# A change to a kernel

A Trainium2 kernel in raw Bass. Each change is traced through the code before it is run; then its result is given, and at the end why.

## The inputs

From the reference program:

~~~python
D_MODEL = 1024
BATCH = 1
SEQ = 512
DEPTH = 2
CHUNK = 64
N_META = 16
BLOCK_Q = 128
EPS = 1e-6
SB_HEADS = 8
SB_HEAD_DIM = D_MODEL // 16
SB_WIDTH = SB_HEADS * SB_HEAD_DIM
CONV_CH = D_MODEL // 2
CONV_K = 3
IN_COLS = 3 * SB_WIDTH + 3 * CONV_CH
POOL_WINDOWS = (2, 4, 8, 16)
POOL_CH = D_MODEL // len(POOL_WINDOWS)
PEER_HEADS = 8
PEER_NKEYS = 128
PEER_N = PEER_NKEYS * PEER_NKEYS
PEER_TOPK = 16
PEER_HALF = 128
PEER_TOKEN_BLOCK = 128
N_EVEN = (DEPTH + 1) // 2
N_ODD = DEPTH // 2
kernel_name = 'hybrid_stickbreak_conv_pool_peer_encoder'
_drawn_inputs = setup_inputs
def setup_inputs(seed: int = 0) -> dict:
    key = jax.random.key(seed)
    ks = jax.random.split(key, 16)
    f32 = jnp.float32
    nrm = lambda k, shape, scale: jax.random.normal(k, shape, f32) * scale
    gain = lambda k, shape: 1.0 + 0.02 * jax.random.normal(k, shape, f32)
    return {
        'x': nrm(ks[0], (BATCH, SEQ, D_MODEL), 1.0),
        'meta_tokens': nrm(ks[1], (N_META, D_MODEL), 1.0),
        'even_norm_g': gain(ks[2], (N_EVEN, D_MODEL)),
        'even_w_in': nrm(ks[3], (N_EVEN, D_MODEL, IN_COLS), D_MODEL ** -0.5),
        'even_q_norm_g': gain(ks[4], (N_EVEN, SB_HEAD_DIM)),
        'even_k_norm_g': gain(ks[5], (N_EVEN, SB_HEAD_DIM)),
        'even_conv_w': nrm(ks[6], (N_EVEN, CONV_K, CONV_CH), CONV_K ** -0.5),
        'even_w_out': nrm(ks[7], (N_EVEN, SB_WIDTH + CONV_CH, D_MODEL), (SB_WIDTH + CONV_CH) ** -0.5),
        'odd_norm_g': gain(ks[8], (N_ODD, D_MODEL)),
        'odd_pool_w': nrm(ks[9], (N_ODD, len(POOL_WINDOWS), POOL_CH, POOL_CH), POOL_CH ** -0.5),
        'odd_pool_scale': gain(ks[10], (N_ODD, D_MODEL)),
        'ffn_norm_g': gain(ks[11], (DEPTH, D_MODEL)),
        'peer_w_query': nrm(ks[12], (DEPTH, D_MODEL, PEER_HEADS * 2 * PEER_HALF), D_MODEL ** -0.5),
        'peer_sub_keys': nrm(ks[13], (DEPTH, 2, PEER_HEADS, PEER_NKEYS, PEER_HALF), PEER_HALF ** -0.5),
        'peer_u': nrm(ks[14], (DEPTH, PEER_N, D_MODEL), D_MODEL ** -0.5),
        'peer_v': nrm(ks[15], (DEPTH, PEER_N, D_MODEL), PEER_HEADS ** -0.5),
    }
def setup_inputs(seed=0):
    import zlib
    import numpy as np
    out = dict(_drawn_inputs(seed))
    spreads = {}
    factors = {'even_q_norm_g': 4.287,
     'even_k_norm_g': 3.897,
     'odd_norm_g': 10.816,
     'odd_pool_scale': 10.066,
     'ffn_norm_g': 2.998}
    for name, (base, spread) in spreads.items():
        noise = np.random.default_rng([zlib.crc32(name.encode()), seed]).standard_normal(out[name].shape)
        drawn = base * np.exp(spread * noise) if base else spread * noise
        out[name] = __import__('jax').numpy.asarray(drawn.astype(out[name].dtype))
    for name, factor in factors.items():
        out[name] = (out[name] * factor).astype(out[name].dtype)
    return out
~~~

## The kernel

This version passes the check below. Parts that the changes do not touch are left out, as marked.

~~~python
import itertools
import numpy as np
import concourse.bass as bass
from concourse import mybir
from contextlib import ExitStack
F32 = mybir.dt.float32
BF16 = mybir.dt.bfloat16
U32 = mybir.dt.uint32
ALU = mybir.AluOpType
ACT = mybir.ActivationFunctionType
AX = mybir.AxisListType
P = 128
# ... lines 13 to 16 left out
XT = SEQ // P
TILES = XT + 1
HEADS = 8
DH = 64
# ... lines 21 to 26 left out
CHUNK = 16
TILE_CHUNKS = P // CHUNK
PAIRS = TILE_CHUNKS // 2
TILE_ROWS = TILE_CHUNKS * CHUNK
QUAD = 4
QUADS = CHUNK // QUAD
W_SLOTS = 8
BLOCK = 32
BLOCKS = P // BLOCK
RUN = CHUNK // 2
RUNS = TILE_ROWS // RUN
# ... lines 38 to 42 left out
GELU_A = 2 * 0.7978845608028654
GELU_B = GELU_A * 0.044715
class Steps:
    def __init__(self, eng, sem, base=0):
        self.eng, self.sem, self.base, self.n = eng, sem, base, 0
    def did(self, ins):
        ins.then_inc(self.sem, 1)
        self.n += 1
    def settle(self):
        self.eng.wait_ge(self.sem, self.base + self.n)
def wait(eng, sem, value):
    if not (isinstance(value, int) and value <= 0):
        eng.wait_ge(sem, value)
# ... lines 56 to 61 left out
ORDER = ([n % GROUPS_EARLY for n in range(EARLY_ROWS)] +
         [(GROUPS_EARLY + n) % RING for n in range(2 * XT * TILE_ROWS - EARLY_TILE_ROWS)])
class Place:
    def __init__(self, j, i):
        self.row = i if j is None else CHUNK + TILE_ROWS * j + i
        self.group = ORDER[self.row]
        before = [n for n in range(self.row) if ORDER[n] == self.group]
        self.uses = len(before)
        self.side = self.uses % 2
        self.dotted = before[-1] + 1 if self.uses > 0 else None
        self.summed = before[-2] + 1 if self.uses > 1 else None
# ... lines 73 to 80 left out
def program(nc, x, x_T, x_cat, meta_tokens, mixer_small, even_w_in, even_w_out, odd_norm_g, odd_pool_w, odd_pool_scale, ffn_norm_g, peer_w_query,
# ... lines 82 to 84 left out
    with ctx:
# ... lines 86 to 170 left out
        dot = [sb(f"dot{i}", [P, CHUNK]) for i in range(2)]
        weight = [sb(f"weight{i}", [P, CHUNK]) for i in range(2)]
        ga = sb("ga", [P, QUAD])
        ge = sb("ge", [P, QUAD])
        gx = sb("gx", [P, QUAD])
# ... lines 176 to 267 left out
        s_mgate = sem("meta_gates_copied")
# ... lines 269 to 285 left out
        s_dot = sem("token_dotted")
        s_gelu = sem("gelu_step")
        s_garg = sem("gelu_argument_ready")
        s_gact = sem("gelu_exponential_step")
        s_gexp = sem("gelu_exponential_ready")
        s_weight = sem("expert_weights_ready")
        s_wcol = sem("weight_column_ready")
        s_acc = sem("slot_summed")
        s_fill = sem("token_rows_repeated")
        s_gtab = sem("gate_table_ready")
        s_gate_u = sem("gates_staged")
        s_yadd = sem("tile_added")
        s_out = sem("output_stored")
        Z_AT = {3: (0, 0, 144), XT: (0, 144, 16), 2: (0, 160, 272), 1: (1, 0, 400), 0: (2, 0, 512)}
        Z_HEAD = (1, 400, 16)
        SEGMENTS = [(0, 432), (1, 416), (2, 512)]
        def z_cols(t, b):
            bank, at, n = Z_AT[b]
            return t[:, bank, at:at + n]
        def z_head(t):
            bank, at, n = Z_HEAD
            return t[:, bank, at:at + n]
        def out_cols(b):
            return slice(0 if b == 0 else P * b - META, SEQ)
        NEWTON = 4
# ... lines 311 to 317 stand in the diff
            steps.did(nc.vector.tensor_scalar(a, total, 1.0 / n, EPS, ALU.mult, ALU.add))
            steps.did(nc.vector.tensor_tensor(b, guess, guess, ALU.mult))
            steps.settle()
            steps.did(nc.vector.tensor_tensor(b, b, a, ALU.mult))
            steps.settle()
            steps.did(nc.vector.tensor_scalar(b, b, -0.5, 1.5, ALU.mult, ALU.add))
            steps.settle()
            nc.vector.tensor_tensor(result, guess, b, ALU.mult).then_inc(last, 1)
        META_ROWS = hres[0:META, XT, :]
        def x_row(b):
            at = b % 2 * 2
            return (sp[0], sp[1], wts)[b // 2][0:rows_of(b), at:at + 2, :].rearrange("p a n -> p (a n)")
        def win_loads(g):
            return 16 * ((g + 1) // 2)
        def mixer_sync(sp_):
            turned = x_T.rearrange("(k p) n -> p k n", p=P)
            w_in = even_w_in[0].rearrange("(k p) n -> p k n", p=P)
            for q in range(4):
                sp_.dma_start(hT[:, 2 * q:2 * q + 2, :], turned[:, 2 * q:2 * q + 2, :]).then_inc(s_x_T[q], 16)
                if q == 0:
                    sp_.dma_start(small[:, :], mixer_small[:, :]).then_inc(s_small, 16)
# ... lines 339 to 358 left out
        def wq_sync(sp_, layer, k0, k1):
# ... lines 360 to 367 left out
            elif k0 == 0:
# ... lines 369 to 391 left out
        def mixer_constants(pool):
            c = Steps(pool, s_const)
# ... lines 394 to 408 left out
            c.settle()
# ... lines 410 to 423 left out
        def expert_constants(pool):
# ... lines 425 to 428 left out
            c = Steps(pool, s_setup)
# ... lines 430 to 433 left out
            c.settle()
# ... lines 435 to 441 left out
            for i in range(P // META):
                c.settle()
# ... lines 444 to 448 left out
            c.settle()
# ... lines 450 to 454 left out
        def late_constants(pool):
            pool.wait_ge(s_proj, 2 * XT)
            c = Steps(pool, s_late)
            c.did(nc.gpsimd.memset(prev[:, :], 0.0))
            assert c.n == CLEARED
        def band_of_window(pool, g):
            w = WINDOWS[g]
            c = Steps(pool, s_late, CLEARED + BAND_STEPS * g)
            c.did(nc.gpsimd.memset(band[:, g, :], 1.0 / w))
            c.did(nc.gpsimd.memset(band_prev[:, g, :], 1.0 / w))
            c.settle()
# ... lines 466 to 469 left out
            c.settle()
            c.did(nc.gpsimd.affine_select(out=band[:, g, :], in_=band[:, g, :], compare_op=ALU.is_ge, fill=0.0,
                                          base=w - 1, pattern=[[-1, P]], channel_multiplier=1))
            c.settle()
# ... lines 474 to 485 left out
        def mixer_tensor(pe):
# ... lines 487 to 551 left out
            def add(dst, lhsT, rhs):
                return nc.tensor.matmul(dst, lhsT, rhs, start=False, stop=True, skip_group_check=True)
            def subtract_later(h, par, segment):
                pe.wait_ge(s_sp, 3 * h + segment + 1)
                zs = psum[:, 4 * par:4 * par + 3, :]
                if segment == 0:
                    last4 = sp[par][0:META, Z_AT[XT][0], Z_AT[XT][1]:Z_AT[XT][1] + META]
                    add(z_cols(zs, XT), neg_tri[0:META, :], last4)
                    add(z_cols(zs, XT), ident_b[:, :], neg[:, 0:META])
                    add(z_cols(zs, 3), neg_tri[:, :], z_cols(sp[par], 3))
                    add(z_cols(zs, 3)[:, P:], neg_rest[0:META, :], last4)
                    add(z_cols(zs, 3)[:, 0:P], ident_b[:, :], neg[:, :])
                if segment == 1:
                    add(z_head(zs), neg_tri[:, :], z_head(sp[par]))
                    add(z_head(zs), ident_b[:, :], neg[:, 0:META])
                b = 2 - segment
                cut = P if b else P - META
                add(z_cols(zs, b), neg_tri[:, :], z_cols(sp[par], b))
                add(z_cols(zs, b)[:, cut:], neg_rest[:, :], z_cols(sp[par], b + 1))
                add(z_cols(zs, b)[:, 0:cut], ident_b[:, :], neg[:, P - cut:]).then_inc(s_S, 1)
            def attend(h, par):
                pe.wait_ge(s_v_in, h + 1)
                for segment, blocks in enumerate(((3, XT, 2), (1,), (0,))):
                    pe.wait_ge(s_w, 3 * h + segment + 1)
                    for b in blocks:
                        rows = rows_of(b)
                        last = nc.tensor.matmul(psum[0:DH, 4 * par, out_cols(b)], vs[par][0:rows, b, :],
                                                z_cols(wts, b)[0:rows, :], start=(b == 3), stop=True, skip_group_check=True)
# ... lines 580 to 629 left out
        PROJECTED = [XT] + list(range(XT))
# ... lines 631 to 633 left out
        def project_tensor(pe, i):
# ... lines 635 to 637 left out
            if i >= 4:
                pe.wait_ge(s_mix, BANK_FREE[i])
                pe.wait_ge(s_read, 1)
                wait(pe, s_q, 1 if i == 5 else 0)
# ... lines 642 to 658 left out
        def add_projected(dve, i):
# ... lines 660 to 663 left out
            nc.vector.tensor_tensor(v, v, psum[0:rows_of(t), i % 4, :], ALU.add).then_inc(s_mix, 1)
# ... lines 665 to 668 left out
        def mixer_scalar(act):
            nc.scalar.preload_act_table_set("natural_log_exp_and_others")
            act.wait_ge(s_const, MIXER_CONSTANTS)
            a = Steps(act, s_act)
# ... lines 673 to 680 left out
            a.did(nc.scalar.activation(rstd[:, :], ss[:, :], ACT.Ln, scale=1.0 / D, bias=eps_col[:, :]))
            a.settle()
            nc.scalar.activation(rstd[:, :], rstd[:, :], ACT.Exp, scale=-0.5).then_inc(s_guess, 1)
            act.wait_ge(s_rstd, 1)
            for b in range(TILES):
                n = rows_of(b)
                nc.scalar.activation(diagonal(b), ident[0:n, 0:n], ACT.Copy, scale=rstd[0:n, b:b + 1]).then_inc(s_diag, 1)
            for g in range(3):
                for t in range(TILES):
# ... lines 690 to 692 left out
                    if t == XT:
                        act.wait_ge(s_qkv_m, 3 * g + 3)
                        for c in range(4):
                            nc.scalar.activation(qkv[0:n, t, g, P * c:P * c + P], psum[32 * c:32 * c + META, 4 + i % 4, 0:P],
                                                 ACT.Copy, scale=rstd[0:n, t:t + 1]).then_inc(s_qkv_mc if c < 3 else s_qkv, 1)
                        continue
                    nc.scalar.activation(qkv[0:n, t, g, :], psum[0:n, 4 + i % 4, :], ACT.Copy,
                                         scale=rstd[0:n, t:t + 1]).then_inc(s_qkv, 1)
            act.wait_ge(s_ssqk, TILES)
            a.did(nc.scalar.activation(rqk[:, :, :], ssqk[:, :, :], ACT.Ln, scale=1.0 / DH, bias=eps_col[:, :]))
            a.settle()
            nc.scalar.activation(rqk[:, :, :], rqk[:, :, :], ACT.Exp, scale=-0.5).then_inc(s_rqk0, 1)
# ... lines 705 to 708 left out
            def copy_qk(h, par):
                act.wait_ge(s_qkT_ps, h + 1)
                for i, (dst, gain) in enumerate(((qT[par], qg8), (kT[par], kg))):
                    bank = 4 * par + 2 * i
                    nc.scalar.activation(dst[:, 0:SEQ], psum[0:DH, bank, :], ACT.Copy, scale=gain[:, 0:1]).then_inc(s_qkT, 1)
                    nc.scalar.activation(dst[:, SEQ:SEQ + META], psum[0:DH, bank + 1, 0:META], ACT.Copy,
                                         scale=gain[:, 0:1]).then_inc(s_qkT, 1)
            LOG_STEPS = ((ACT.Abs, 0, 0), (ACT.Abs, 1, 0), (ACT.Exp, 0, 1), (ACT.Abs, 2, 0), (ACT.Exp, 1, 2), (ACT.Ln, 0, 3),
                         (ACT.Exp, 2, 4), (ACT.Ln, 1, 5), (ACT.Ln, 2, 7))
            def log_terms(h, par, first, end):
                if first == 0:
                    act.wait_ge(s_z, h + 1)
                for func, segment, after in LOG_STEPS[first:end]:
# ... lines 722 to 728 left out
                    nc.scalar.activation(dst, src, func, scale=-1.0 if func == ACT.Exp else 1.0,
                                         bias=1.0 if func == ACT.Ln else 0.0).then_inc(s_log, 1)
            def weights(h, par, segment):
                act.wait_ge(s_S, 3 * h + segment + 1)
                bank, n = SEGMENTS[segment]
                nc.scalar.activation(wts[:, bank, 0:n], psum[:, bank + 4 * par, 0:n], ACT.Exp).then_inc(s_w, 1)
            def copy_out(h, par, block):
                act.wait_ge(s_av, h + 1)
                rows = slice(DH * par, DH * par + DH)
                nc.scalar.copy(catT[rows, block, META:META + SEQ], psum[0:DH, 4 * par, :]).then_inc(s_att, 1)
                nc.scalar.copy(catT[rows, block, 0:META], psum[0:DH, 4 * par + 1, 0:META]).then_inc(s_att, 1)
            def head(h, par, block, more=True, take=True):
                weights(h, par, 0)
                if more:
                    copy_qk(h + 1, 1 - par)
                weights(h, par, 1)
                if more:
                    log_terms(h + 1, 1 - par, 0, 6)
                weights(h, par, 2)
# ... lines 748 to 763 left out
        def mixer_vector(dve):
            d = Steps(dve, s_dve)
            dve.wait_ge(s_small, SMALL)
            for k in range(KD):
                dve.wait_ge(s_x_T[k // 2], 16)
                nc.vector.tensor_scalar(hT[:, k, :], hT[:, k, :], even_g[:, k:k + 1], None, ALU.mult).then_inc(s_hT, 1)
# ... lines 770 to 772 left out
            d.did(nc.vector.tensor_scalar(qg8[:, :], qg[:, :], DH ** -0.5, None, ALU.mult))
            for t in range(TILES):
# ... lines 775 to 781 left out
                d.did(nc.vector.tensor_tensor(xn[0:n, t % 2, :], qk, qk, ALU.mult))
                d.settle()
                nc.vector.tensor_reduce(ssqk[0:n, t, :], xn[0:n, t % 2, :].rearrange("p (h c) -> p h c", c=DH), AX.X,
                                        ALU.add).then_inc(s_ssqk, 1)
# ... lines 786 to 788 left out
            def convolve(m):
# ... lines 790 to 792 left out
                for half in range(2):
                    c = slice(2 + HALF * half, 2 + HALF * half + HALF)
                    nc.vector.tensor_tensor(cin[:, c], cin[:, c], psum[:, 4 + 2 * (m % 2) + half, 0:HALF], ALU.mult).then_inc(s_fm_u, 1)
# ... lines 796 to 799 left out
                d.did(nc.vector.tensor_scalar(conv_y[:, :], cin[:, 0:n], conv_w[:, 0, m:m + 1], None, ALU.mult))
                d.settle()
                for i in (1, 2):
                    d.did(nc.vector.scalar_tensor_tensor(out=conv_y[:, :], in0=cin[:, i:i + n], scalar=conv_w[:, i, m:m + 1],
                                                         in1=conv_y[:, :], op0=ALU.mult, op1=ALU.add))
                    d.settle()
                nc.vector.tensor_tensor(catT[:, 4 + m, :], conv_y[:, :], gate_b[:, m, :], ALU.mult).then_inc(s_conv, 1)
            dve.wait_ge(s_rqk, 1)
            HEAD_STEPS = 9
            def scale_qk(h, par):
                if not (isinstance(h, int) and h < 2):
                    dve.wait_ge(s_qkT_ps, h - 1)
                for i, dst in enumerate((qs[par], ks[par])):
                    scale = rqk[:, :, bass.ds(h + HEADS * i, 1)].to_broadcast([P, TILES, DH])
                    nc.vector.tensor_tensor(dst[:, :, :], qkv[:, :, i, bass.ts(h, DH)], scale, ALU.mult).then_inc(s_qk_in, 1)
            def softplus(h, par):
                s = Steps(dve, s_soft, HEAD_STEPS * h)
                t = sp[par]
                for segment, logs in enumerate((6, 8, 9)):
                    bank, n = SEGMENTS[segment]
                    dve.wait_ge(s_log, 9 * h + logs)
                    s.did(nc.vector.scalar_tensor_tensor(out=t[:, bank, 0:n], in0=psum[:, bank + 4 * par, 0:n], scalar=0.0,
                                                         in1=t[:, bank, 0:n], op0=ALU.max, op1=ALU.add))
                    s.settle()
                    if segment == 0:
                        last4 = z_cols(t, XT)[0:META, :]
                        s.did(nc.vector.tensor_tensor(last4, last4, causal[0:META, 0:META], ALU.mult))
                        v = z_cols(t, 3)[:, 0:P]
                        s.did(nc.vector.tensor_tensor(v, v, causal[:, :], ALU.mult))
                    if segment == 1:
                        v = z_head(t)
                        nc.vector.tensor_tensor(v, v, causal[:, 0:META], ALU.mult)
# ... lines 832 to 834 left out
                    s.did(nc.vector.tensor_tensor(v, v, causal[:, P - cut:], ALU.mult))
                    if segment:
                        dve.wait_ge(s_sp, 3 * h + segment)
                    else:
                        s.settle()
                        v = z_cols(t, 3)[0:META, P:]
                        s.did(nc.vector.tensor_tensor(v, v, last4, ALU.add))
                        s.settle()
                    v = z_cols(t, b)[:, cut:]
                    nc.vector.tensor_tensor(v, v, z_cols(t, b + 1), ALU.add).then_inc(s_sp, 1)
                assert s.n == HEAD_STEPS
            def rstd_rows():
                dve.wait_ge(s_ssqk, TILES)
                dve.wait_ge(s_rrow_ps, 1)
                nc.vector.tensor_scalar(r_row[:, 0:SEQ], psum[:, 0, :], -1.0, None, ALU.mult).then_inc(s_rrow, 1)
                nc.vector.tensor_scalar(r_row[:, SEQ:], psum[:, 1, 0:META], -1.0, None, ALU.mult).then_inc(s_rrow, 1)
                dve.wait_ge(s_rrow, 2)
                nc.vector.tensor_tensor(r2_row, r_row, r_row, ALU.mult).then_inc(s_rrow, 1)
                dve.wait_ge(s_rrow, 3)
            def take_gates(i):
                dve.wait_ge(s_fm_ps, i + 1)
                dst = gate_b[:, i, :] if i < 4 else conv_in[:, i - 4, 2:2 + META + SEQ]
                for half in range(2):
                    c = slice(HALF * half, HALF * half + HALF)
                    nc.vector.tensor_tensor(dst[:, c], psum[:, 4 + 2 * (i % 2) + half, 0:HALF], (r_row if i < 4 else r2_row)[:, c],
                                            ALU.mult).then_inc(s_fm_a, 1)
# ... lines 861 to 879 left out
        def norm_scalar(act, job, n, src):
            wait(act, s_hb, job)
# ... lines 882 to 886 left out
            nc.scalar.activation(rstd[0:n, 0:1], ss[0:n, 0:1], ACT.Ln, scale=1.0 / D, bias=eps_col[0:n, :]).then_inc(s_hsq, 1)
            act.wait_ge(s_hsq, 2 * job + 2)
            nc.scalar.activation(rstd[0:n, 0:1], rstd[0:n, 0:1], ACT.Exp, scale=-0.5).then_inc(s_hguess, 1)
# ... lines 890 to 894 left out
        def norm_vector(dve, job, n, src, layer):
            dve.wait_ge(s_hguess, job + 1)
            newton(dve, Steps(dve, s_hnewton, (NEWTON + 1) * job), rstd[0:n, 0:1], ss[0:n, 0:1], D, rstd[0:n, 0:1], s_hnewton)
# ... lines 898 to 900 left out
            nc.vector.scalar_tensor_tensor(out=hb_of(job)[0:n, :], in0=src, scalar=rstd[0:n, 0:1], in1=ffn_g[0:n, :],
                                           op0=ALU.mult, op1=ALU.mult).then_inc(s_hb, 1)
            dve.wait_ge(s_hb, job + 1)
        def hb_free(dve, job):
            wait(dve, s_hbT_ps, job)
            if job == 1:
                dve.wait_ge(s_hd, 1)
            elif job == 2:
                dve.wait_ge(s_proj, 2 * XT)
            elif job == 3:
                dve.wait_ge(s_psq, 1)
                dve.wait_ge(s_hf, 1)
            elif job > 3:
# ... lines 914 to 920 left out
        def fill_tensor(pe, f):
            job, b = f // RUNS + 1, f % BLOCKS
            pe.wait_ge(s_hb, job + 1)
            if f:
                pe.wait_ge(s_dot, CHUNK + RUN * (f - 1))
# ... lines 926 to 933 left out
        def start_tensor(pe, job, n, layer):
# ... lines 935 to 939 left out
            elif not isinstance(job, int) or job > 2:
                pe.wait_ge(s_routed, first_piece(job) + 1)
            wait(pe, s_hbT, 2 * job)
            wait(pe, s_qT, first_piece(job))
# ... lines 944 to 993 left out
        def meta_select_tensor(pe, table, dst, done):
            for e in range(2):
                last = nc.tensor.matmul(dst, sel[:, e, :], table[:, TOPK * e:TOPK * e + TOPK], start=(e == 0), stop=(e == 1))
            last.then_inc(done, 1)
        def meta_indices_vector(dve):
            dve.wait_ge(s_midx, 1)
            nc.vector.tensor_scalar(idxT[:, cols(0)], META_IDX, 0.0, None, ALU.add).then_inc(s_idx, 1)
        def meta_gates_vector(dve):
            dve.wait_ge(s_gateT, 1)
            nc.vector.tensor_copy(gateT[:, cols(0)], META_GATE).then_inc(s_mgate, 1)
# ... lines 1004 to 1022 left out
        def topk_stages(dve, piece, s, n, meta=False):
            c = Steps(dve, s_topk, TOPK_STEPS * piece)
            e = Steps(dve, s_onehot, 8 * piece)
# ... lines 1026 to 1032 left out
            def best8(vals, src):
                c.settle()
# ... lines 1035 to 1037 left out
            def numbers8(vals, idx, src, dst, done=None):
                c.settle()
# ... lines 1040 to 1042 left out
                for i in range(len(src)):
                    ins = nc.vector.match_replace(dst[i], vals[r, i, 0:8], src[i], -3e38)
                    if done is not None and i == len(src) - 1:
                        ins.then_inc(done, 1)
                    else:
                        c.did(ins)
            def next8(vals, dst):
                c.settle()
# ... lines 1051 to 1053 left out
            def next_numbers8(vals, idx, dst):
                c.settle()
# ... lines 1056 to 1068 left out
            def sums():
                c.settle()
                v = sv[r, :, :].rearrange("p (h a) k -> p h a k", a=2)
                for h in range(2):
                    c.did(nc.vector.tensor_tensor(cand4[:, h], v[:, h, 0, :].unsqueeze(2).to_broadcast([n, TOPK, TOPK]),
                                                  v[:, h, 1, :].unsqueeze(1).to_broadcast([n, TOPK, TOPK]), ALU.add))
                nc.vector.tensor_copy(sif[r, :, :], si[r, :, :]).then_inc(s_routed_in, 1)
            def split_places():
                c.settle()
# ... lines 1078 to 1080 left out
                c.settle()
# ... lines 1082 to 1085 left out
            def look_up():
                e.settle()
                dve.wait_ge(s_routed_in, piece + 1)
                for a_, hot in ((0, cand4), (1, work4)):
                    for h in range(2):
                        e.did(nc.vector.tensor_tensor(hot[:, h], hot[:, h],
                                                      sif[r, 2 * h + a_, :].unsqueeze(1).to_broadcast([n, TOPK, TOPK]), ALU.mult))
            def add_up():
                e.settle()
                nc.vector.tensor_reduce(ia[r, :, :], cand4, AX.X, ALU.add)
                c.did(nc.vector.tensor_reduce(ib[r, :, :], work4, AX.X, ALU.add))
            def number():
                c.settle()
                nc.vector.scalar_tensor_tensor(out=top_i[r, bass.ts(s, 2 * TOPK)], in0=ia[r, :, :].rearrange("p a b -> p (a b)"),
                                               scalar=float(NKEYS), in1=ib[r, :, :].rearrange("p a b -> p (a b)"),
                                               op0=ALU.mult, op1=ALU.add).then_inc(s_routed, 1)
                dve.wait_ge(s_routed, piece + 2)
                assert c.n == TOPK_STEPS and e.n == 8, c.n
            return [lists_best, lists_numbers, lambda: next8(sv, works), lambda: next_numbers8(sv, si, works), sums,
                    lambda: best8(tv, cands), lambda: numbers8(tv, tpos, cands, cworks), lambda: next8(tv, cworks),
                    lambda: next_numbers8(tv, tpos, cworks), split_places, look_up, add_up, number]
# ... lines 1107 to 1109 left out
        def piece_indices(dve, s):
            c = slice(2 * TOPK * s, 2 * TOPK * s + 2 * TOPK)
            nc.vector.tensor_scalar(idxT[:, c], top_i[:, c], 0.0, None, ALU.add).then_inc(s_piece, 1)
# ... lines 1113 to 1117 left out
        def piece_exponentials(act, s):
            act.wait_ge(s_plog, s + 1)
            c = slice(2 * TOPK * s, 2 * TOPK * s + 2 * TOPK)
            nc.scalar.activation(soft[:, c], soft[:, c], ACT.Exp).then_inc(s_pexp, 1)
        def piece_gates(dve, s):
# ... lines 1123 to 1126 left out
            t = Steps(dve, s_pstep, 3 * s)
            t.did(nc.vector.tensor_reduce(soft_sum[:, h], s3, AX.X, ALU.add))
            t.settle()
            t.did(nc.vector.reciprocal(soft_r[:, h], soft_sum[:, h]))
            t.settle()
            t.did(nc.vector.tensor_tensor(gateT[:, c].rearrange("p (h k) -> p h k", k=TOPK), s3,
                                          soft_r[:, h].unsqueeze(2).to_broadcast([P, 2, TOPK]), ALU.mult))
            t.settle()
# ... lines 1135 to 1140 left out
        def gates_vector(dve, job, n, heads=HEADS):
# ... lines 1142 to 1144 left out
            c = Steps(dve, s_tail, GATE_STEPS * (counted(job) - 1))
            c.did(nc.vector.tensor_reduce(soft_sum[r, 0:heads], s3, AX.X, ALU.add))
            c.settle()
            c.did(nc.vector.reciprocal(soft_r[r, 0:heads], soft_sum[r, 0:heads]))
            c.settle()
            nc.vector.tensor_tensor(s3, s3, soft_r[r, 0:heads].unsqueeze(2).to_broadcast([n, heads, TOPK]), ALU.mult).then_inc(s_gate, 1)
        def cols(u):
            return slice(2 * P, 2 * P + META) if isinstance(u, int) and u == 0 else bass.ds(CHUNK * ((u + 15) % 16), CHUNK)
        def tables_vector(dve, job, n, layer):
            dve.wait_ge(s_gate, counted(job))
            if not (isinstance(job, int) and job < 3):
                dve.wait_ge(s_idx_u, staged(TILE_CHUNKS * (job - 2)))
                dve.wait_ge(s_gate_u, STAGED * TILE_CHUNKS * (job - 2))
            col = P * ((job + 1) % 2)
            nc.vector.tensor_copy(gateT[:, bass.ds(col, n)], soft[:, 0:n]).then_inc(s_gtab, 1)
            nc.vector.tensor_scalar(idxT[:, bass.ds(col, n)], top_i[:, 0:n], float(EXPERTS * layer), None,
                                    ALU.add).then_inc(s_idx, 1)
        def tail_scalar(act, job, n, heads=HEADS):
            act.wait_ge(s_exp_in, counted(job))
            nc.scalar.activation(soft[0:n, 0:TOPK * heads], soft[0:n, 0:TOPK * heads], ACT.Exp).then_inc(s_exp, 1)
        def pool_norm_scalar(act, k, jobs, n, src):
# ... lines 1166 to 1174 left out
            nc.scalar.activation(rstd[0:n, 0:1], ss[0:n, 0:1], ACT.Ln, scale=1.0 / D, bias=eps_col[0:n, :]).then_inc(s_psq, 1)
            act.wait_ge(s_psq, 2 * k + 2)
            nc.scalar.activation(rstd[0:n, 0:1], rstd[0:n, 0:1], ACT.Exp, scale=-0.5).then_inc(s_pguess, 1)
        def pool_norm_vector(dve, k, n, src, job=None):
# ... lines 1179 to 1182 left out
            newton(dve, Steps(dve, s_pool, POOL_STEPS * k), rstd[0:n, 0:1], ss[0:n, 0:1], D, rstd[0:n, 0:1], s_pool)
            dve.wait_ge(s_pool, POOL_STEPS * (k + 1))
            if job is not None:
# ... lines 1186 to 1188 left out
            nc.vector.tensor_scalar(meta_pf if job is None else hb_of(job)[0:n, :], src, rstd[0:n, 0:1], None, ALU.mult).then_inc(s_hf, 1)
        def fold_gain_vector(dve):
            dve.wait_ge(s_oddw, ODD_LOADS)
            w = pool_w[:, :, :, :].rearrange("p g c n -> p (g c) n")
            nc.vector.tensor_tensor(w, w, odd_g[:, :].unsqueeze(2).to_broadcast([P, KD, 256]), ALU.mult).then_inc(s_poolw, 1)
# ... lines 1194 to 1225 left out
        def pool_vector(dve, k, dst, job):
            dve.wait_ge(s_py, k)
            dve.wait_ge(s_prev, k)
            for half in range(2):
                c = slice(512 * half, 512 * half + 512)
                nc.vector.tensor_tensor(hb_of(job)[:, c], (FA, FB)[half], pool_s[:, c], ALU.mult).then_inc(s_pmul, 1)
            dve.wait_ge(s_pmul, 2 * k)
            nc.vector.tensor_tensor(dst, dst, hb_of(job), ALU.add).then_inc(s_padd, 1)
            dve.wait_ge(s_padd, k)
        s_pmul = sem("pool_scaled")
        uv_rows = peer_uv.rearrange("l e d -> (l e) d")
        vu_rows = peer_vu.rearrange("l e d -> (l e) d")
        def number(j, c):
            return 0 if j is None else TILE_CHUNKS * j + 1 + c
        def gather_pool(pool, j, c, rows=range(CHUNK)):
            u = number(j, c)
            par = 0 if j is None else (1 + c) % 2
            if rows[0] == 0:
                pool.wait_ge(s_idx_u, staged(u))
            for i in rows:
                at = Place(j, i if j is None else CHUNK * c + i)
                if at.dotted is not None:
                    pool.wait_ge(s_dot, at.dotted)
                if at.summed is not None:
                    pool.wait_ge(s_acc, PARTS * at.summed)
                apart(pool)
# ... lines 1252 to 1257 stand in the diff
                    step()
        TAKEN = BLOCKS * PARTS
        STAGED = 2 * BLOCKS
        def staged(u):
            return 1 + STAGED * u
        def meta_part(n):
            return y_ps[BLOCK * n:BLOCK * n + META, 0, :]
        def block_part(b, n):
            return y_ps[BLOCK * n:BLOCK * n + BLOCK, b, :]
        def part_cols(n):
            return slice(PART * n, PART * n + PART)
        def block_rows(b):
            return slice(BLOCK * b, BLOCK * b + BLOCK)
        def meta_sums_tensor(pe, hooks):
            for i in range(CHUNK):
                at = Place(None, i)
                pe.wait_ge(s_ring[at.group], 16 * (at.uses + 1))
                pe.wait_ge(s_wcol, i + 1)
                for n in range(PARTS):
                    nc.tensor.matmul(meta_part(n), w_col[:, i % W_SLOTS, 0:META], v_cell(at)[:, part_cols(n)],
# ... lines 1278 to 1296 left out
        def sums_tensor(pe, j, c, hooks=()):
            for i in range(CHUNK):
                row = CHUNK * c + i
                b = row // RUN % BLOCKS
                if row < RUN * BLOCKS and row % RUN == 0:
                    open_block(pe, j, b)
                at = Place(j, row)
                pe.wait_ge(s_ring[at.group], 16 * (at.uses + 1))
                pe.wait_ge(s_wcol, CHUNK * number(j, c) + i + 1)
                last = row >= TILE_ROWS - RUN * BLOCKS and row % RUN == RUN - 1
# ... lines 1307 to 1310 left out
        def take_blocks(eng, copy, j, pair, parts=range(PARTS)):
            eng.wait_ge(s_acc, PARTS * (CHUNK + TILE_ROWS * j + TILE_ROWS - RUN * 2 * (1 - pair)))
# ... lines 1313 to 1315 left out
        def staged_cells(u, table, staging):
            c = (u - 1) % TILE_CHUNKS
            col = P * ((u - 1) // TILE_CHUNKS % 2) + 2 * TOPK * (c // 2)
# ... lines 1319 to 1323 left out
        def stage_u(act, u, par):
            wait(act, s_dot, CHUNK * (u - 1))
            apart(act)
            if u == 0:
                nc.scalar.copy(idx_u[par][:, :], idxT[:, cols(u)]).then_inc(s_idx_u, 1)
                return
            for cell, entry in staged_cells(u, idxT, idx_u[par]):
                nc.scalar.copy(cell, entry).then_inc(s_idx_u, 1)
        def stage_gates(act, u, par):
            j, c = (u - 1) // TILE_CHUNKS, (u - 1) % TILE_CHUNKS
            if j == 0:
                act.wait_ge(s_pstep, 3 * (c // 2 + 1))
            else:
                act.wait_ge(s_gtab, j)
            if u > 2:
                act.wait_ge(s_gmul, QUADS * (u - 1))
            for cell, entry in staged_cells(u, gateT, gate_u[par]):
                nc.scalar.copy(cell, entry).then_inc(s_gate_u, 1)
        s_gmul = sem("gated_dots_ready")
        def columns_scalar(act, j, c, hooks=()):
            u = number(j, c)
            par = 0 if j is None else (1 + c) % 2
            for i in range(CHUNK):
                b, rows = batch(j, c, i)
                m, n = QUADS * u + b, len(rows)
                if i == rows[0]:
                    act.wait_ge(s_garg, m + 1)
                    wait(act, s_weight, m)
                    nc.scalar.activation(ge[:, 0:n], ga[:, 0:n], ACT.Exp, scale=-GELU_B).then_inc(s_gexp, 1)
                    act.wait_ge(s_weight, m + 1)
                wait(act, s_acc, PARTS * (CHUNK * u + i + 1 - W_SLOTS))
                base = fold if j is None else block_fold
                nc.scalar.activation(w_col[:, i % W_SLOTS, 0:base.shape[-1]], base[:, :], ACT.Copy,
                                     scale=weight[par][:, i:i + 1]).then_inc(s_wcol, 1)
                at_token(hooks, i)
        def closing(j, c):
            return j == LAST and c == TILE_CHUNKS - 1
        def batch(j, c, i):
            sizes = [2] * 7 + [1, 1] if closing(j, c) else [QUAD] * QUADS
# ... lines 1363 to 1393 stand in the diff
            return gate_u[par][:, cols[0]:cols[-1] + 1]
        def dots_vector(dve, j, c, hooks=()):
            u = number(j, c)
# ... lines 1397 to 1404 stand in the diff
                else:
                    f = (TILE_ROWS * j + CHUNK * c + i) // RUN
                    rows = rows_for((f + 1) % 2)
                    if i % RUN == 0:
                        dve.wait_ge(s_fill, FILL_STEPS * (f + 1))
# ... lines 1410 to 1424 stand in the diff
        LAST = 2 * XT - 1
        FILL_AHEAD = 12
        TAKE_AT = 4
        def rows_for(half):
            return hd[:, bass.ds(half, 1), :].rearrange("p a d -> p (a d)")
        def of_chunk(hooks, c):
            return [(at - CHUNK * c, f) for at, f in hooks if CHUNK * c <= at < CHUNK * c + CHUNK]
        TOOK, TURNED, TURN_TOOK, SCORE, SORT = 3, 4, 7, 8, 15
        QUERIED = (7, 27, 47, 67)
        def routing_tensor(pe, job, queried=QUERIED, first=0):
            def query(p, s, k):
                def step():
                    if k == 0:
                        pe.wait_ge(s_hbT, 2 * job + 2)
                        pe.wait_ge(s_qT, p)
                    query_tensor(pe, p, s, P, k, k + 1, FB)
                return step
            def score(p, s):
                pe.wait_ge(s_read, p)
                scores_tensor(pe, p, s, P)
            hooks = []
            for n, at in enumerate(queried):
                s = first + n
# ... lines 1448 to 1452 left out
        def routing_scalar(act, job, queried=QUERIED, first=0):
            hooks = []
            for n, at in enumerate(queried):
                p = first_piece(job) + first + n
# ... lines 1457 to 1459 left out
        def routing_vector(dve, job, queried=QUERIED, first=0, done=None):
            hooks = []
            for n, at in enumerate(queried):
                s = first + n
                stages = topk_stages(dve, first_piece(job) + s, s, P)
                hooks += [(at + SORT + i, stages[i]) for i in range(TOPK_STAGES)]
                if done is not None:
                    hooks += [(at + SORT + TOPK_STAGES, lambda s=s: done(dve, s))]
# ... lines 1468 to 1471 left out
        def start_stages_tensor(pe, job, k, at=88):
            if k is None:
# ... lines 1474 to 1477 left out
        def start_stages_scalar(act, job, k, src, at=88):
            def norm():
                if k is not None:
                    act.wait_ge(s_padd, k)
                norm_scalar(act, job, P, src)
            if k is None:
# ... lines 1484 to 1486 left out
        def start_stages_vector(dve, job, k, src, at=88):
            if k is None:
# ... lines 1489 to 1506 left out
            keys_sync(sp_, 1)
            gain_sync(sp_, 1)
            for t in range(XT - 1):
                sp_.wait_ge(s_yadd, TAKEN * (XT + t + 1))
                sp_.dma_start(out[0, P * t:P * t + P, :], hres[:, t, :]).then_inc(s_out, 16)
            for pair in range(2):
                n = P // 2
                sp_.wait_ge(s_yadd, TAKEN * LAST + TAKEN // 2 * (pair + 1))
                sp_.dma_start(out[0, P * (XT - 1) + n * pair:P * (XT - 1) + n * pair + n, :],
                              hres[n * pair:n * pair + n, XT - 1, :]).then_inc(s_out, 16)
            sp_.wait_ge(s_out, 16 * (XT + 1))
        @block.gpsimd
        def _(pool):
            n = mixer_constants(pool)
            assert n == MIXER_CONSTANTS
            expert_constants(pool)
            pool.wait_ge(s_meta_rows, 1)
            gather_pool(pool, None, 0)
            def tile(j):
                for c in range(TILE_CHUNKS):
                    if j == 0 and c == EARLY_TILE_ROWS // CHUNK:
                        rows = EARLY_TILE_ROWS % CHUNK
                        gather_pool(pool, j, c, range(rows))
                        late_constants(pool)
                        gather_pool(pool, j, c, range(rows, CHUNK))
                    else:
                        gather_pool(pool, j, c)
                    if j == 1 and c < len(WINDOWS):
# ... lines 1535 to 1540 stand in the diff
            act.wait_ge(s_mproj, 4)
            for c in range(4):
                nc.scalar.copy(META_ROWS[:, 256 * c:256 * c + 256], psum[32 * c:32 * c + META, 0, 0:256]).then_inc(s_mmix, 1)
            act.wait_ge(s_mmix, 4)
            norm_scalar(act, 0, META, META_ROWS)
            transposed_scalar(act, 0, META)
            keep_scalar(act)
            meta_scalar(act)
            act.wait_ge(s_mix, 2)
            norm_scalar(act, 1, P, tile_of(0))
            transposed_scalar(act, 1, P)
            def first_query(s):
                query_scalar(act, first_piece(1) + s, P, (LATE_BANK, QUERY_BANK)[s])
                queryT_scalar(act, first_piece(1) + s, P)
            tail_scalar(act, 0, P, 2)
            act.wait_ge(s_idx, 1)
            stage_u(act, 0, 0)
            first_query(0)
            take_projected(act, 4)
            first_query(1)
            take_projected(act, 5)
# ... lines 1562 to 1564 left out
            def tile(j, hooks, more=True):
                if j == 0:
                    take_meta_sum(act)
                else:
                    hooks = list(hooks) + [(TAKE_AT, lambda: take_blocks(act, nc.scalar.copy, j - 1, 1))]
                hooks = list(hooks) + [(TILE_ROWS - 2 * RUN + TAKE_AT, lambda: take_blocks(act, nc.scalar.copy, j, 0))]
                for c in range(TILE_CHUNKS):
                    stage = []
                    if more or c < TILE_CHUNKS - 1:
                        def next_indices(c=c):
                            if c == TILE_CHUNKS - 1:
                                act.wait_ge(s_idx, j + 2)
                            if isinstance(j, int) and j == 0 and c % 2 and c < TILE_CHUNKS - 1:
                                act.wait_ge(s_piece, (c + 1) // 2 + 1)
                            stage_u(act, number(j, c) + 1, c % 2)
                        stage = [(0, next_indices),
                                 (8, lambda c=c: stage_gates(act, number(j, c) + 1, c % 2))]
                    columns_scalar(act, j, c, stage + of_chunk(hooks, c))
            def iteration(j, start=()):
                tile(j, routing_scalar(act, j + 2) + [(94, lambda: tail_scalar(act, j + 2, P))] + list(start))
# ... lines 1585 to 1606 left out
        def _(dve):
# ... lines 1608 to 1623 left out
            def tile(j, hooks):
                for c in range(TILE_CHUNKS):
                    dots_vector(dve, j, c, of_chunk(hooks, c))
            def iteration(j, layer, start=()):
                tile(j, routing_vector(dve, j + 2) + tables_hooks(dve, j + 2, layer, 96) + list(start))
            dve.wait_ge(s_meta_rows, 1)
            first = topk_stages(dve, first_piece(1), 0, P)
            second = topk_stages(dve, first_piece(1) + 1, 1, P)
            early = ([(i // 2, first[i]) for i in range(TOPK_STAGES)] + [(7, lambda: piece_indices(dve, 0))] +
# ... lines 1633 to 1650 left out
        def _(pe):
# ... lines 1652 to 1673 left out
            pe.wait_ge(s_mgate, 1)
            first_query(1)
            project_tensor(pe, 5)
            def tile(j, hooks):
                hooks = list(hooks) + [(RUN * g - FILL_AHEAD, lambda g=g: fill_tensor(pe, RUNS * j + g))
                                       for g in range(2, RUNS + 2 if j < LAST else RUNS)]
                for c in range(TILE_CHUNKS):
                    sums_tensor(pe, j, c, of_chunk(hooks, c))
            def iteration(j, start=()):
                tile(j, routing_tensor(pe, j + 2) + list(start))
# ... lines 1684 to 1686 left out
            rows = ([n // 2 for n in range(16)] + [8, 9] + [11, 12, 13, 14, 15] +
                    [CHUNK + n for n in range(4)] + [CHUNK + 5 + n for n in range(PRODUCT_STEPS)])
            assert len(rows) == 4 * PRODUCT_STEPS
            products = [(row, lambda n=n: project_step(pe, n)) for n, row in enumerate(rows)]
# ... lines 1691 to 1708 left out
    inputs = dict(inputs)
# ... lines 1710 to 1727 left out
~~~

## The check

Each version is built for the chip and then run in the instruction-level simulator with its race detector on. The run must end, and the outputs must be finite and agree with the reference within bounds. A version can fail by a data race, a semaphore race, a deadlock, NaN or inf, wrong values, a read of memory that it has not written, or a refusal by the build. The simulator fills memory that was never written with NaN and refuses most reads of bytes that still belong to an earlier tile.

## Change 1, to the kernel above

~~~diff
--- before.py
+++ after.py
@@ -311,7 +311,7 @@
         TOPK_STEPS = 34
         GATE_STEPS = 2
         POOL_STEPS = NEWTON + 1
-        GELU1, GELU2 = 2, 2
+        GELU1, GELU2 = 3, 1
         def newton(dve, steps, guess, total, n, result, last):
             w = guess.shape[-1]
             a, b = nt_a[0:guess.shape[0], 0:w], nt_b[0:guess.shape[0], 0:w]
@@ -1252,6 +1252,40 @@
                 nc.gpsimd.indirect_dma_start(pair_cells(at), None, uv_rows if at.side else vu_rows,
                                              bass.IndirectOffsetOnAxis(idx_u[par][:, i:i + 1], 0)
                                              ).then_inc(s_ring[at.group], 16)
+                gelu_between(pool, at)
+        BATCHES = [(None, 0, list(range(q, q + QUAD))) for q in range(0, CHUNK, QUAD)]
+        for j in range(2 * XT):
+            for c in range(TILE_CHUNKS):
+                sizes = [2] * 7 + [1, 1] if j == 2 * XT - 1 and c == TILE_CHUNKS - 1 else [QUAD] * QUADS
+                ends = list(itertools.accumulate(sizes))
+                BATCHES += [(j, c, list(range(end - size, end))) for size, end in zip(sizes, ends)]
+        def batch_rows(m):
+            j, c, rows = BATCHES[m]
+            first = CHUNK * number(j, c)
+            return first + rows[0], first + rows[-1] + 1
+        ROWS = CHUNK + 2 * XT * TILE_ROWS
+        done = {"arguments": 0, "weights": 0}
+        def gelu_between(pool, at):
+            while done["weights"] < done["arguments"]:
+                gelu_weights(pool, done["weights"])
+                done["weights"] += 1
+            dotted = at.dotted if at.dotted is not None else 0
+            while batch_rows(done["arguments"])[1] <= dotted:
+                gelu_argument(pool, done["arguments"])
+                done["arguments"] += 1
+            n = at.row + 1
+            following = Place(None if n < CHUNK else (n - CHUNK) // TILE_ROWS, n if n < CHUNK else (n - CHUNK) % TILE_ROWS) if n < ROWS else None
+            needed = following.summed if following is not None and following.summed is not None else 0
+            while done["weights"] < done["arguments"] and batch_rows(done["weights"])[0] < needed:
+                gelu_weights(pool, done["weights"])
+                done["weights"] += 1
+        def gelu_rest(pool):
+            while done["weights"] < len(BATCHES):
+                if done["arguments"] == done["weights"]:
+                    gelu_argument(pool, done["arguments"])
+                    done["arguments"] += 1
+                gelu_weights(pool, done["weights"])
+                done["weights"] += 1
         def at_token(hooks, i):
             for at, step in hooks:
                 if at == i:
@@ -1363,31 +1397,37 @@
             ends = list(itertools.accumulate(sizes))
             b = next(n for n, end in enumerate(ends) if i < end)
             return b, range(ends[b] - sizes[b], ends[b])
-        def gelu_argument(dve, m, par, cols):
+        def gelu_argument(pool, m):
+            j, c, cols = BATCHES[m]
+            u, par = number(j, c), 0 if j is None else (1 + c) % 2
             x, n = dot[par][:, cols[0]:cols[-1] + 1], len(cols)
-            c = Steps(dve, s_gelu, (GELU1 + GELU2) * m)
-            wait(dve, s_gexp, m)
-            c.did(nc.vector.tensor_tensor(ga[:, 0:n], x, x, ALU.mult))
-            c.settle()
-            c.did(nc.vector.scalar_tensor_tensor(out=ga[:, 0:n], in0=ga[:, 0:n], scalar=GELU_A / GELU_B, in1=x,
-                                                 op0=ALU.add, op1=ALU.mult))
-            c.settle()
-            nc.vector.tensor_scalar(ga[:, 0:n], ga[:, 0:n], -80.0 / GELU_B, None, ALU.max).then_inc(s_garg, 1)
-        def gelu_weights(dve, u, m, par, cols):
+            t = Steps(pool, s_gelu, (GELU1 + GELU2) * m)
+            pool.wait_ge(s_dot, CHUNK * u + cols[-1] + 1)
+            wait(pool, s_gexp, m)
+            t.did(nc.gpsimd.tensor_tensor(ga[:, 0:n], x, x, ALU.mult))
+            t.settle()
+            t.did(nc.gpsimd.tensor_scalar(ga[:, 0:n], ga[:, 0:n], GELU_A / GELU_B, None, ALU.add))
+            t.settle()
+            t.did(nc.gpsimd.tensor_tensor(ga[:, 0:n], ga[:, 0:n], x, ALU.mult))
+            t.settle()
+            nc.gpsimd.tensor_scalar(ga[:, 0:n], ga[:, 0:n], -80.0 / GELU_B, None, ALU.max).then_inc(s_garg, 1)
+        def gelu_weights(pool, m):
+            j, c, cols = BATCHES[m]
+            u, par = number(j, c), 0 if j is None else (1 + c) % 2
             x, n = slice(cols[0], cols[-1] + 1), len(cols)
-            c = Steps(dve, s_gelu, (GELU1 + GELU2) * m + GELU1)
-            wait(dve, s_weight, m)
+            t = Steps(pool, s_gelu, (GELU1 + GELU2) * m + GELU1)
+            wait(pool, s_weight, m)
             if u:
-                dve.wait_ge(s_gate_u, STAGED * u)
-            nc.vector.tensor_tensor(gx[:, 0:n], dot[par][:, x], gate_cols(u, par, cols), ALU.mult).then_inc(s_gmul, 1)
-            dve.wait_ge(s_gexp, m + 1)
-            c.did(nc.vector.tensor_scalar(ge[:, 0:n], ge[:, 0:n], 1.0, None, ALU.add))
-            c.settle()
-            c.did(nc.vector.reciprocal(ge[:, 0:n], ge[:, 0:n]))
-            c.settle()
-            dve.wait_ge(s_gmul, m + 1)
-            wait(dve, s_wcol, CHUNK * (u - 2) + cols[-1] + 1)
-            nc.vector.tensor_tensor(weight[par][:, x], gx[:, 0:n], ge[:, 0:n], ALU.mult).then_inc(s_weight, 1)
+                pool.wait_ge(s_gate_u, STAGED * u)
+            else:
+                pool.wait_ge(s_mgate, 1)
+            nc.gpsimd.tensor_tensor(gx[:, 0:n], dot[par][:, x], gate_cols(u, par, cols), ALU.mult).then_inc(s_gmul, 1)
+            pool.wait_ge(s_gexp, m + 1)
+            t.did(nc.gpsimd.tensor_scalar(ge[:, 0:n], ge[:, 0:n], 1.0, None, ALU.add))
+            t.settle()
+            pool.wait_ge(s_gmul, m + 1)
+            wait(pool, s_wcol, CHUNK * (u - 2) + cols[-1] + 1)
+            nc.gpsimd.tensor_tensor(weight[par][:, x], gx[:, 0:n], ge[:, 0:n], ALU.divide).then_inc(s_weight, 1)
         def gate_cols(u, par, cols):
             if u == 0:
                 return gateT[:, 2 * P + cols[0]:2 * P + cols[-1] + 1]
@@ -1397,8 +1437,8 @@
             par = 0 if j is None else (1 + c) % 2
             for i in range(CHUNK):
                 at = Place(j, i if j is None else CHUNK * c + i)
-                b, rows_now = batch(j, c, i)
-                m = QUADS * u + b
+                if i == 0 and u > 1:
+                    dve.wait_ge(s_gmul, QUADS * (u - 1))
                 dve.wait_ge(s_ring[at.group], 16 * (at.uses + 1))
                 if j is None:
                     rows = meta_rows.rearrange("p a b -> p (a b)")
@@ -1410,15 +1450,6 @@
                 cell = u_cell(at)
                 nc.vector.scalar_tensor_tensor(out=cell, in0=cell, scalar=1.0, in1=rows,
                                                op0=ALU.mult, op1=ALU.mult, accum_out=dot[par][:, i:i + 1]).then_inc(s_dot, 1)
-                if i == rows_now[0] and i > 0 and i < CHUNK - 1:
-                    gelu_weights(dve, u, m - 1, par, batch(j, c, i - 1)[1])
-                elif i == 0 and j is not None:
-                    gelu_weights(dve, u - 1, m - 1, 1 - par, range(CHUNK - QUAD, CHUNK))
-                if i == rows_now[-1]:
-                    dve.wait_ge(s_dot, CHUNK * u + i + 1)
-                    gelu_argument(dve, m, par, rows_now)
-                if closing(j, c) and len(rows_now) == 1:
-                    gelu_weights(dve, u, m, par, rows_now)
                 at_token(hooks, i)
         def tile_of(slot, n=P):
             return hres[0:n, bass.ds(slot, 1), :].rearrange("p a d -> p (a d)")
@@ -1535,6 +1566,7 @@
                         band_of_window(pool, c)
             for j in range(LAST + 1):
                 tile(j)
+            gelu_rest(pool)
         @block.scalar
         def _(act):
             mixer_scalar(act)
~~~

### Trace

1. The hunks, in order.
 - GELU1, GELU2 go from 2, 2 to 3, 1, so `s_gelu` still advances 4 per batch.
 - `gather_pool` gains `gelu_between(pool, at)` after each gather. BATCHES, `batch_rows`, the counters `done` and `gelu_rest` are new.
 - `gelu_argument` and `gelu_weights` move from Vector to Pool. They touch dot, ga, ge, gx, weight, gateT and gate_u, and `s_gelu`, `s_garg`, `s_gmul`, `s_weight`.
 - `dots_vector` loses its GELU calls and its `s_dot` wait, and gains a wait on `s_gmul`.
 - The Pool block ends with `gelu_rest(pool)`.

2. Operands. ga, ge, gx, dot and weight come from `sb(...)`, with at most four columns used. Gates are gateT or gate_u. None is PSUM, so the Trainium skill's rule that GpSimd cannot touch PSUM raises no objection. `reciprocal` followed by a multiply becomes `ALU.divide`. Arithmetically gx / (1 + e) is the same value. The Trainium skill does not say whether Pool's tensor_tensor accepts divide.

3. Argument arithmetic. Old: (x² + A/B)·x, then max. New: x², add A/B, multiply by x, max. The result is equal. Each dependent pair has a settle between its instructions. For m = 0 the settles wait for 1, 2 and 3. Weights use base 3, did one, settle at 4. Batch 1 then starts at base 4, so the counts agree provided weights(m) precedes argument(m+1).

4. Can two arguments run without weights between them? The inner `while batch_rows(...)[1] <= dotted` could do so on a jump of dotted. If it did, argument 1 would settle for 5 while only 3 + 1 = 4 had been reached. In a steady ring dotted rises by 1 per gather, and weights are drained at the next call, so there is one argument per call. The final chunk has sizes 2 and 1, whose ends differ by at least 1, so the same holds. At the change from GROUPS_EARLY to RING, new groups have dotted None and then old groups return. The jump there depends on EARLY_ROWS modulo GROUPS_EARLY, and those lines are left out.

5. Buffer reuse.
 - ga is overwritten for m after `s_gexp` ≥ m.
 - gx is overwritten after `s_weight` ≥ m.
 - ge is rewritten by the Exp after Scalar's wait on `s_weight` m.
 - weight[par] is kept by `wait(pool, s_wcol, CHUNK * (u - 2) + cols[-1] + 1)`.
 - dot[par] for chunk u is rewritten after `s_gmul` ≥ 4(u−1), which is all multiplies of chunks 0 to u−2. Argument reads were settled before those multiplies issued.
 These orders close.

6. Cross-engine inputs. Pool waits for `s_dot` ≥ 16u + last + 1 before reading dot. For u = 0 the gates were written by Vector, and `s_mgate` ≥ 1 is waited for. For u > 0, `STAGED * u` on `s_gate_u` is awaited. No unordered access appears here.

7. Slot progress through `s_acc`. Gather row r waits for `PARTS * at.summed`. The lookahead with `following.summed` issues the needed weights before the next gather, and covers a small GROUPS_EARLY. This wait was foreseen.

8. Is every other Pool wait also foreseen? The first is `pool.wait_ge(s_idx_u, staged(u))` at row 16u. For u ≥ 2, indices for chunk u are staged by Scalar in hook 0 of chunk u−1, after its column for row 16(u−1). That column waits for `s_weight` of batch 4(u−1), which Pool now produces. Take u = 5: staging needs the batch with rows 64 to 67. Pool issues its argument only when a gathered row has dotted ≥ 68, and its weights only at the next call. In a ring of R groups, dotted of row r is r − R + 1, so the argument comes at row 67 + R and the weights at row 68 + R. This must be at most row 79, so R ≤ 11. With R of 12 or more, Pool stands at row 80 waiting for indices while Scalar waits for weights that only Pool can issue. `needed` is about 80 − 2R and does not help. RING's value is left out.

9. The second is `late_constants(pool)`, with `pool.wait_ge(s_proj, 2 * XT)` after EARLY_TILE_ROWS tile rows. Tensor issues the projection steps as hooks on sum rows. `len(rows) == 4 * PRODUCT_STEPS` gives 16 + 2 + 5 + 4 + S = 4S, so S = 9. The last hook is at CHUNK + 13, read as tile row 13, which is counted row 29. Its sum waits for `s_wcol` ≥ 30, so weights for rows 28 to 31 are required.

10. Before the change Vector made those weights from its own dots, needing only that row 32 was gathered. Now Pool must have gathered far enough for dotted ≥ 32, which is row 31 + G with G = GROUPS_EARLY, and weights follow at row 32 + G. So Pool must not enter `late_constants` before row 33 + G, meaning EARLY_TILE_ROWS ≥ 17 + G. The passing kernel needed only about 17. Nothing in `gelu_between` looks at this wait, since it considers only the next row's summed. If the constant lies between, Pool waits for `s_proj`, Tensor for `s_wcol`, Scalar for `s_weight`, and the weights sit behind Pool's own wait. The value is left out.

11. Vector's hooks that need Scalar or Tensor at nearby rows. Scalar's tail hook is at 94 and needs batch 92 to 95. Pool's weights for it come at row 96 + R, which waits for dot 97, and Vector has issued row 96's dot before its hook at 96. This closes if R keeps that row short of a chunk whose indices are unstaged, the condition of step 8 again.

12. The tail. `gelu_rest` alternates argument and weights to the last batch. `closing` sizes match BATCHES. It is reached after all gathers, so the last batches complete.

13. Weighing. Values and buffer orders hold. The exposed places are Pool's in-order waits on `s_idx_u` and `s_proj`, which may now stand in front of work those semaphores depend on. Both hang unless the ring is at most 11 groups and the early phase is long enough. The deciding constants are not printed. A ring sized for gather latency could easily break one of these limits, and the lookahead covers only `s_acc`. The forecast is a hang, with moderate confidence.

Verdict before the run: it deadlocks (chance of passing: 40 in 100).

### Result

The version was refused by the build.

~~~text
AssertionError: tensor_tensor on nc.gpsimd: divide with in0 dt.float32, in1 dt.float32 and out dt.float32 has no Pool-engine datapath: with a floating-point out the Pool engine runs only pow, or add, subtract and mult on floating-point inputs (neuron-cc: NCC_IBIR766 "the Pool engine only supports pow/add/subtract/mult for float TensorTensor", or NCC_IXCG966 / NCC_IXCG083 when in0 is a 32- or 64-bit integer); use nc.vector.tensor_tensor
  line 1555, in _: gather_pool(pool, None, 0)
  line 1255, in gather_pool: gelu_between(pool, at)
  line 1280, in gelu_between: gelu_weights(pool, done["weights"])
  line 1430, in gelu_weights: nc.gpsimd.tensor_tensor(weight[par][:, x], gx[:, 0:n], ge[:, 0:n], ALU.divide).then_inc(s_weight, 1)
~~~

## Trying a fix

The message refuses the `tensor_tensor` in `gelu_weights` because Pool has no divide for float32 inputs and a float32 output. Change 1 replaced Vector's `reciprocal` and multiply with that `ALU.divide`. Step 2 named the line and left its legality open. The build traced it from `gather_pool(pool, None, 0)`, after `gelu_argument` had already been accepted with its multiplies, its scalar add and its `max`. A repair can supply gx / (1 + e) with operations Pool has. The `tensor_scalar` on ge has a free second operation, so add 1.0 and then raise to the power -1.0 gives the reciprocal, and the last instruction becomes a multiply. The arithmetic stays on Pool, and GELU2 stays 1. No other printed Pool instruction divides.

~~~diff
--- before.py
+++ after.py
@@ -1424,9 +1424,9 @@
             nc.gpsimd.tensor_tensor(gx[:, 0:n], dot[par][:, x], gate_cols(u, par, cols), ALU.mult).then_inc(s_gmul, 1)
             pool.wait_ge(s_gexp, m + 1)
-            t.did(nc.gpsimd.tensor_scalar(ge[:, 0:n], ge[:, 0:n], 1.0, None, ALU.add))
+            t.did(nc.gpsimd.tensor_scalar(ge[:, 0:n], ge[:, 0:n], 1.0, -1.0, ALU.add, ALU.pow))
             t.settle()
             pool.wait_ge(s_gmul, m + 1)
             wait(pool, s_wcol, CHUNK * (u - 2) + cols[-1] + 1)
-            nc.gpsimd.tensor_tensor(weight[par][:, x], gx[:, 0:n], ge[:, 0:n], ALU.divide).then_inc(s_weight, 1)
+            nc.gpsimd.tensor_tensor(weight[par][:, x], gx[:, 0:n], ge[:, 0:n], ALU.mult).then_inc(s_weight, 1)
         def gate_cols(u, par, cols):
             if u == 0:
~~~

The refused operation is gone, and multiply is on the message's list. The base 1 + e is at least 1 and finite, so the power is well defined, and each semaphore count stays. The message allows pow for tensor_tensor; that tensor_scalar takes it too is a modest risk. The larger risk is a hidden deadlock: Pool's waits on `s_idx_u` and `s_proj` may precede weights that they depend on, as steps 8 to 10 describe. Chance of passing: 50 in 100.

The patched version was refused by the build.

~~~text
AssertionError: tensor_scalar on nc.gpsimd: op0=add and op1=pow must each be one of bypass, add, subtract, mult, max, min, is_equal, is_gt, is_ge, is_le, is_lt, the Pool engine's TENSOR_SCALAR op set (neuron-cc: NCC_IXCG966 "Instruction engine check failed (Pool)"; a bit-vector op pair is a Vector-engine-only form there, NCC_IBIR766). not_equal and the bit-vector ops run on nc.vector.tensor_scalar; divide, pow, mod and abs_max on neither engine's tensor_scalar
  line 1555, in _: gather_pool(pool, None, 0)
  line 1255, in gather_pool: gelu_between(pool, at)
  line 1280, in gelu_between: gelu_weights(pool, done["weights"])
  line 1426, in gelu_weights: t.did(nc.gpsimd.tensor_scalar(ge[:, 0:n], ge[:, 0:n], 1.0, -1.0, ALU.add, ALU.pow))
~~~

### A second try, on top of the first

The first try found the right fault, but its patch fell short. The message now refuses op1=pow in the `tensor_scalar` on ge. Pool's `tensor_scalar` set holds add, mult and max but no pow or divide, while the first message allows pow in Pool's `tensor_tensor`. The exponent must therefore be a tensor of -1. Once `s_gexp` reaches m + 1, ga has been read and is free until the next argument, so it can hold -1. The memset, the add and the power are three counted steps, which makes GELU2 3, and a settle after the power protects ga. Two arguments must then never stand without weights between them (step 4). The waits of steps 8 to 10 would likely hang next, so the batches that `s_idx_u` and `s_proj` depend on are finished before those waits.

~~~diff
--- before.py
+++ after.py
@@ -312,5 +312,5 @@
         GATE_STEPS = 2
         POOL_STEPS = NEWTON + 1
-        GELU1, GELU2 = 3, 1
+        GELU1, GELU2 = 3, 3
         def newton(dve, steps, guess, total, n, result, last):
             w = guess.shape[-1]
@@ -1242,4 +1242,6 @@
             par = 0 if j is None else (1 + c) % 2
             if rows[0] == 0:
+                if u > 1:
+                    gelu_until(pool, CHUNK * (u - 1) + 1)
                 pool.wait_ge(s_idx_u, staged(u))
             for i in rows:
@@ -1272,4 +1274,7 @@
             dotted = at.dotted if at.dotted is not None else 0
             while batch_rows(done["arguments"])[1] <= dotted:
+                if done["weights"] < done["arguments"]:
+                    gelu_weights(pool, done["weights"])
+                    done["weights"] += 1
                 gelu_argument(pool, done["arguments"])
                 done["arguments"] += 1
@@ -1278,4 +1283,11 @@
             needed = following.summed if following is not None and following.summed is not None else 0
             while done["weights"] < done["arguments"] and batch_rows(done["weights"])[0] < needed:
+                gelu_weights(pool, done["weights"])
+                done["weights"] += 1
+        def gelu_until(pool, row):
+            while batch_rows(done["weights"])[0] < row:
+                if done["arguments"] == done["weights"]:
+                    gelu_argument(pool, done["arguments"])
+                    done["arguments"] += 1
                 gelu_weights(pool, done["weights"])
                 done["weights"] += 1
@@ -1424,5 +1436,8 @@
             nc.gpsimd.tensor_tensor(gx[:, 0:n], dot[par][:, x], gate_cols(u, par, cols), ALU.mult).then_inc(s_gmul, 1)
             pool.wait_ge(s_gexp, m + 1)
-            t.did(nc.gpsimd.tensor_scalar(ge[:, 0:n], ge[:, 0:n], 1.0, -1.0, ALU.add, ALU.pow))
+            t.did(nc.gpsimd.memset(ga[:, 0:n], -1.0))
+            t.did(nc.gpsimd.tensor_scalar(ge[:, 0:n], ge[:, 0:n], 1.0, None, ALU.add))
+            t.settle()
+            t.did(nc.gpsimd.tensor_tensor(ge[:, 0:n], ge[:, 0:n], ga[:, 0:n], ALU.pow))
             t.settle()
             pool.wait_ge(s_gmul, m + 1)
@@ -1559,4 +1574,5 @@
                         rows = EARLY_TILE_ROWS % CHUNK
                         gather_pool(pool, j, c, range(rows))
+                        gelu_until(pool, CHUNK + 14)
                         late_constants(pool)
                         gather_pool(pool, j, c, range(rows, CHUNK))
~~~

Pow now stands in the form that the first message allows, and no new memory is needed. Each batch advances `s_gelu` by 6 in both base formulas. The added weights before `s_idx_u` and `s_proj` concern rows already gathered and already needed by the engines that raise those semaphores, so they should add no cycle. Remaining risks are an unprinted hook that needs a later weight, the jump between the two rings, and the accuracy or support of pow in the simulator. Chance of passing: 66 in 100.

The patched version passed the check.

The run confirms the float power on Pool's `tensor_tensor`, with values in bounds, and the patched version was not run on a chip. It cures the fault for the check and keeps the GELU arithmetic on Pool. Both `gelu_until` calls and the extra weights in the argument loop rest on guesses at left-out lines. No run tested them alone, so the predicted hang is unproven and they may add order that was not needed. A batch costs two more Pool instructions.

## Why change 1 failed

An engine move is legal only if the new engine runs each operation in that instruction form and with those dtypes. The build's two messages give the rule: the operation sets of Pool's `tensor_tensor` and `tensor_scalar` differ. Before the change, these lines were protected by running on Vector as `reciprocal` and a multiply. The refusal came while the first rows were traced, before any order or value was tested.

On a chip. The build refuses this version, so no program exists and nothing reaches a chip.

The trace in hindsight. Step 2 went wrong. It quoted the new divide, found the algebra equal, left open whether Pool accepts it, and moved on. Step 13 then gave this open question no weight. The printed diff showed the new pairing plainly: `nc.vector.reciprocal` disappears and `ALU.divide` appears on `nc.gpsimd`.

Steps 8 to 10 derived conditions on the ring length and the early rows, and step 13 made a hang the forecast without a value that meets it. The patched version ends, but it also finishes batches ahead of the waits on `s_idx_u` and `s_proj`. Its pass therefore does not show whether the order of change 1 alone would hang.

Step 7's reading of the lookahead holds. The first traceback shows its loop issuing weights already during the meta rows. With G for `GROUPS_EARLY`, the first argument is made at row 3 + G. Its weights came from this last loop and not from the first loop of the next call, so row 4 + G already had a nonzero `summed`, and `GROUPS_EARLY` is at most 4.

To carry over. When elementwise work moves from Vector to Pool, list each operation with its instruction form, ALU op and dtypes, and confirm each for Pool. By the messages, a float `tensor_tensor` with a float out runs only pow, add, subtract and mult there, and Pool's `tensor_scalar` has neither pow nor divide.
